# A change to a kernel

A Trainium2 kernel in Tile. Each change is traced through the code before it is run; then its result is given, and at the end why.

## The inputs

From the reference program:

~~~python
D_MODEL = 1024
BATCH = 1
SEQ = 512
DEPTH = 2
GRID_W = 64
CTX_LEN = 256
HEAD_DIM = 64
ROPE_FREQS = HEAD_DIM // 4
ROPE_THETA = 10000.0
Q_BLOCK = 128
EPS = 1e-6
ATTN_SCALE = HEAD_DIM ** -0.5
FOURIER_GROUP_DIM = 64
FOURIER_GROUPS = (3 * D_MODEL // 8) // FOURIER_GROUP_DIM
FOURIER_WIDTH = FOURIER_GROUPS * FOURIER_GROUP_DIM
DIFF_HEADS = D_MODEL // 256
DIFF_QK_WIDTH = DIFF_HEADS * 2 * HEAD_DIM
DIFF_V_DIM = 2 * HEAD_DIM
DIFF_V_WIDTH = DIFF_HEADS * DIFF_V_DIM
GQA_Q_HEADS = D_MODEL // 128
GQA_GROUP = 4
GQA_KV_HEADS = GQA_Q_HEADS // GQA_GROUP
GQA_Q_WIDTH = GQA_Q_HEADS * HEAD_DIM
GQA_KV_WIDTH = GQA_KV_HEADS * HEAD_DIM
CONV_WIDTH = 3 * D_MODEL // 8
CONV_KERNEL = 31
N_BRANCHES = 4
D_FF = 4 * D_MODEL
N_MOD = 6
KV_SIZES = (DIFF_QK_WIDTH, DIFF_V_WIDTH, GQA_KV_WIDTH, GQA_KV_WIDTH)
REST_SIZES = (FOURIER_WIDTH, DIFF_QK_WIDTH, GQA_Q_WIDTH, 2 * CONV_WIDTH, N_BRANCHES * D_MODEL)
KV_COLS = sum(KV_SIZES)
IN_COLS = KV_COLS + sum(REST_SIZES)
def setup_inputs(seed=0):
    out = dict(first_inputs(seed))
    for name, value in second_inputs(seed + 1).items():
        if name != "x":
            out[name + "_2"] = value
    return out
def setup_inputs(seed=0):
    import zlib
    import numpy as np
    out = dict(_drawn_inputs(seed))
    spreads = {}
    factors = {'g_pre_mix': 5.258,
     'g_post_mix': 5.6,
     'g_pre_mlp': 5.24,
     'g_post_mlp': 5.543,
     'q_norm': 8.0,
     'k_norm': 8.0,
     'diff_lambda': 6.058,
     'diff_subln': 8.0,
     'conv_dw_bias': 8.0,
     'conv_ln_g': 8.0,
     'conv_ln_b': 8.0,
     'norm_g_2': 3.197,
     'mla_q_a_norm_2': 8.0,
     'mla_kv_a_norm_2': 8.0,
     'mla_q_norm_2': 8.0,
     'mla_k_norm_2': 8.0,
     'swa_q_norm_2': 8.0,
     'swa_k_norm_2': 8.0,
     'swa_sinks_2': 200.0}
    for name, (base, spread) in spreads.items():
        noise = np.random.default_rng([zlib.crc32(name.encode()), seed]).standard_normal(out[name].shape)
        drawn = base * np.exp(spread * noise) if base else spread * noise
        out[name] = __import__('jax').numpy.asarray(drawn.astype(out[name].dtype))
    for name, factor in factors.items():
        out[name] = (out[name] * factor).astype(out[name].dtype)
    return out
~~~

## The kernel

This version passes the check below. Parts that the changes do not touch are left out, as marked.

~~~python
import itertools
import math
from collections import deque
from contextlib import ExitStack, contextmanager
import numpy as np
import concourse.bass as bass
import concourse.tile as tile
from concourse import mybir
from concourse._compat import with_exitstack
F32 = mybir.dt.float32
F32R = mybir.dt.float32r
BF16 = mybir.dt.bfloat16
# ... lines 13 to 20 left out
SEQ = 512
CTX = 256
# ... lines 23 to 72 left out
class Net:
    def __init__(self, ctx, tc, I, out):
        self.tc, self.nc, self.I, self.out = tc, tc.nc, I, out
        self.V, self.A, self.G, self.P = tc.nc.vector, tc.nc.scalar, tc.nc.gpsimd, tc.nc.tensor
        pool = lambda **k: ctx.enter_context(tc.tile_pool(**k))
        self.cp = pool(name="cp", bufs=1)
        self.wp = pool(name="wp", bufs=1)
        self.hp = pool(name="hp", bufs=8)
        self.dr = pool(name="dr", bufs=1, space=DRAM)
        self.nd = 0
    def mark(self, name):
        pass
    def dma(self, out, in_):
        self.nc.sync.dma_start(out=out, in_=in_)
    def split(self, hi, lo, src):
        self.A.copy(out=hi, in_=src)
        self.V.tensor_tensor(out=lo, in0=src, in1=hi.bitcast(F32), op=ALU.subtract)
    def split_by(self, hi, lo, src, g):
        self.A.activation(out=hi, in_=src, func=AF.Copy, scale=g)
        self.V.scalar_tensor_tensor(out=lo, in0=src, scalar=g, in1=hi.bitcast(F32), op0=ALU.mult, op1=ALU.subtract)
    def raw(self, shape, name="raw"):
        return self.wp.tile(shape, F32, tag="wr", name=name, bufs=NR)
    def wpiece(self, segs, nk, cols):
        raw = self.raw([128, nk, cols])
        for ap, off, n in segs:
            self.dma(raw[:, :, off:off + n], ap)
        h = self.wp.tile([128, nk, cols], F32R, tag="wh", name="wh", bufs=NW)
        l = self.wp.tile([128, nk, cols], F32R, tag="wl", name="wl", bufs=NW)
        self.split(h, l, raw)
        return h, l
    def mm3(self, out, items, first=True, last=True):
        n = len(items)
        mm = self.P.matmul
        for k, (lh, ll, rh, rl) in enumerate(items):
            mm(out=out, lhsT=lh, rhs=rh, start=first and k == 0, stop=False)
            mm(out=out, lhsT=lh, rhs=rl, start=False, stop=False)
            mm(out=out, lhsT=ll, rhs=rh, start=False, stop=last and k == n - 1)
    def mmps(self, cols=512, tag="mm"):
        return self.ps.tile([128, cols], F32, tag=tag, name=tag, bufs=self.pbufs[tag])
    @contextmanager
    def phase(self, name, **pbufs):
        with self.tc.tile_pool(name=name, bufs=1, reuse_waits="tile") as p, \
                self.tc.tile_pool(name="ps" + name, bufs=1, space=PSUM, reuse_waits="tile") as ps:
# ... lines 116 to 130 left out
    def weave(self, tasks, fills, depth):
        tasks, fills = deque(tasks), deque(fills)
        mt, ft = sum(t[2] for t in tasks), sum(f[1] for f in fills)
        md = fd = 0.0
        done, active = set(), []
        while tasks or active:
            while tasks and len(active) < depth and not set(tasks[0][3]) - done:
                active.append(tasks.popleft())
            assert active
            for t in list(active):
                if next(t[0], self) is self:
                    active.remove(t)
                    done.add(t[4])
                    continue
                md += t[2] / t[1]
                while fills and fd + fills[0][1] / 2 <= md * ft / mt:
                    f, c = fills.popleft()
                    fd += c
                    f()
        for f, _ in fills:
            f()
    def wview(self, w):
        return w.rearrange("(k p) f -> p k f", p=128)
    def dtile(self, shape, name):
        self.nd += 1
        nm = f"{name}{self.nd}"
        return self.dr.tile(shape, F32, tag=nm, name=nm)
    def consts(self):
        cp, I = self.cp, self.I
# ... lines 160 to 166 left out
        at = 0
# ... lines 168 to 186 left out
        self.V.tensor_copy(out=self.pc, in_=tp)
# ... lines 188 to 191 left out
        cp, I = self.c1, self.I
# ... lines 193 to 195 left out
        self.A.activation(out=t, in_=x, func=AF.Tanh, scale=0.5)
        self.V.scalar_tensor_tensor(out=t, in0=t, scalar=1.0, in1=x, op0=ALU.add, op1=ALU.mult)
        self.cst = cp.tile([128, 8, 32], F32, name="cst")
        self.V.memset(self.cst, 0.0)
        self.V.tensor_scalar(out=self.cst[:, :, 0:2], in0=t.rearrange("p (v k) -> p k v", v=2), scalar1=0.5, scalar2=None,
                             op0=ALU.mult)
# ... lines 202 to 208 left out
        self.V.tensor_copy(out=self.bcol, in_=tp)
    def setup2(self):
        cp, I = self.c1, self.I
# ... lines 212 to 229 left out
        pool, bufs = self.wm
# ... lines 231 to 255 left out
        pool, bufs = self.wm
        mr = pool.tile([128, 512], F32, tag="wm", name="mrow", bufs=bufs)
        self.A.copy(out=mr, in_=ps)
        return mr
    def mods_end(self, l, ch, mr, tag):
        I = self.I
        kind, half = ch // 2, ch % 2
# ... lines 263 to 278 left out
    def mods_gain(self, l, which, half):
        o = self.pc_off["g_pre_mix" if which == 0 else "g_pre_mlp"] + l * 8 + half * 4
        ks = slice(half * 4, half * 4 + 4)
        gv = self.pc[:, o:o + 4].unsqueeze(2).to_broadcast([128, 4, 2])
        self.V.scalar_tensor_tensor(out=self.modG[l][:, which, ks], in0=self.modc[l][:, 2 * which + 1, ks], scalar=1.0,
                                    in1=gv, op0=ALU.add, op1=ALU.mult)
# ... lines 285 to 287 left out
        cp, I, V, A = self.c1, self.I, self.V, self.A
# ... lines 289 to 294 left out
        V.tensor_scalar(out=self.qg, in0=qn, scalar1=0.125, scalar2=None, op0=ALU.mult)
# ... lines 296 to 310 left out
        V.tensor_tensor(out=lt[:, 4:6], in0=l4[:, :, 0], in1=l4[:, :, 1], op=ALU.mult)
        s2 = cp.tile([128, 2], F32, tag="ls", name="ls")
        V.tensor_reduce(out=s2, in_=lt[:, 4:6], axis=AX.X, op=ALU.add)
        A.activation(out=s2, in_=s2, func=AF.Exp)
        n = cp.tile([128, 1], F32, name=f"nlam{l}")
        V.tensor_scalar(out=n, in0=s2[:, 1:2], scalar1=s2[:, 0:1], scalar2=-lam_init, op0=ALU.subtract, op1=ALU.add)
        self.nlam[l] = n
        sb = cp.tile([128, 1], F32, name=f"sub{l}")
        V.tensor_scalar(out=sb, in0=self.col("diff_subln", l, 0, 1), scalar1=1.0 - lam_init, scalar2=None, op0=ALU.mult)
        self.sub[l] = sb
    def new_hT(self, pool, T, tag):
        gs = [[pool.tile([128, 4, T], F32R, tag=f"{tag}{p}", name=f"{tag}{p}", bufs=2) for _ in range(2)] for p in "hl"]
        return [[g[k // 4][:, k % 4] for k in range(KD)] for g in gs] + gs
    def norm_tile(self, pool, x, G, S, hT, t):
        A, V = self.A, self.V
        self.unit_rms(pool, x)
        ts = slice(t * 128, t * 128 + 128)
        for kk in range(2):
            tp = self.mmps(512, "tp")
            for q in range(4):
                self.transpose(tp[:, q * 128:q * 128 + 128], x[kk][:, q * 128:q * 128 + 128])
            f = x[kk].rearrange("p (k c) -> p k c", k=4)
            for q in range(4):
                k = 4 * kk + q
                src = tp[:, q * 128:q * 128 + 128]
                if S is None:
                    A.activation(out=f[:, q], in_=src, func=AF.Copy, scale=G(k))
                else:
                    A.activation(out=f[:, q], in_=src, func=AF.Identity, scale=G(k), bias=S(k))
            self.split(hT[2][kk][:, :, ts], hT[3][kk][:, :, ts], f)
# ... lines 341 to 348 left out
    def hview(self, tt, k):
        hT, t = (self.hx, tt) if tt < 4 else (self.hc, tt - 4)
        ts = slice(t * 128, t * 128 + 128)
        return hT[0][k][:, ts], hT[1][k][:, ts]
    def proj_nat(self, pieces, tt, c0, c1):
        ps = self.mmps(512)
# ... lines 355 to 359 left out
    def nat_pieces(self, wv, segs, nk=2):
# ... lines 361 to 378 left out
        for T, t0, yd in streams:
# ... lines 380 to 413 left out
        V = self.V
        t1 = ap.tile([128, n * 64], F32, tag="rt1", name="rt1", bufs=1)
        t2 = ap.tile([128, n * 64], F32, tag="rt2", name="rt2", bufs=1)
        V.tensor_tensor(out=t1.rearrange("p (s d) -> p s d", d=64), in0=src.rearrange("p (s d) -> p s d", d=64),
                        in1=cos.unsqueeze(1).to_broadcast([128, n, 64]), op=ALU.mult)
# ... lines 419 to 431 left out
    def put_k(self, U, tt, src):
        ks = slice(tt * 128, tt * 128 + 128)
# ... lines 434 to 436 left out
        V, A = self.V, self.A
        isq = tt < 4 or full
        c0 = 0 if isq else 128
        ps = self.proj_nat(pieces, tt, c0, 384)
# ... lines 441 to 461 left out
        self.A.activation(out=sq[:, :n * 64], in_=src, func=AF.Square)
        ss = ap.tile([128, 4], F32, tag="ss", name="ss", bufs=4)
        self.V.tensor_reduce(out=ss[:, :n], in_=sq[:, :n * 64].rearrange("p (h d) -> p h d", d=64), axis=AX.X, op=ALU.add)
# ... lines 465 to 467 left out
        V, A = self.V, self.A
        ps = self.proj_nat(pieces, tt, 0, 256)
# ... lines 470 to 486 left out
        V = self.V
        ps = self.proj_nat(pieces, tt, 0, 256)
# ... lines 489 to 508 left out
    def scores(self, q, k, k0, K, b):
        S = self.ps.tile([128, 1024], F32, tag="S", name="S", bufs=self.pbufs["S"])
# ... lines 511 to 518 left out
        self.V.tensor_reduce(out=st[:, 0:1], in_=S[:, :K], axis=AX.X, op=ALU.max, negate=True)
        E = ap.tile([128, 768], F32, tag="E", name="E", bufs=self.nE)
        self.A.activation(out=E[:, :K], in_=S[:, :K], func=AF.Exp, bias=st[:, 0:1], accum_out=st[:, 1:2])
        return E, st
    def p_transposed(self, ap, E, nkt, dst):
        for i in range((nkt + 2) // 3):
# ... lines 525 to 528 left out
            hi, lo = dst(i, n)
            self.split(hi, lo, tp[:, :n * 128].rearrange("p (k c) -> p k c", k=n))
    def attn_diff(self, ap, l, U, tt, yst):
        self.mark("adiff")
        V, A = self.V, self.A
# ... lines 534 to 538 left out
        V.reciprocal(out=r[:, 0:1], in_=s0[:, 1:2])
        V.reciprocal(out=r[:, 1:2], in_=s1[:, 1:2])
        V.scalar_tensor_tensor(out=r[:, 2:3], in0=r[:, 1:2], scalar=s0[:, 1:2], in1=self.nlam[l], op0=ALU.mult,
                               op1=ALU.mult)
        V.scalar_tensor_tensor(out=E0[:, :K], in0=E1[:, :K], scalar=r[:, 2:3], in1=E0[:, :K], op0=ALU.mult, op1=ALU.add)
        pts = []
        def dst(i, n):
            h, lo = [ap.tile([128, 3, 128], F32R, tag="PT", name="pt", bufs=self.nPT) for _ in range(2)]
# ... lines 547 to 549 left out
        O = self.mmps(256, "tp")
# ... lines 551 to 556 left out
        A.copy(out=o, in_=O[:, 128:256])
        V.tensor_tensor(out=o, in0=O[:, 0:128], in1=o, op=ALU.add)
        sq = ap.tile([128, 256], F32, tag="sq", name="osq", bufs=1)[:, :128]
        ss = ap.tile([128, 1], F32, tag="oss", name="oss", bufs=4)
        A.activation(out=sq, in_=o, func=AF.Square, scale=r[:, 0:1], accum_out=ss)
        rs = self.rstd(ap, ss, 128)
        V.tensor_scalar(out=o, in0=o, scalar1=r[:, 0:1], scalar2=rs, op0=ALU.mult, op1=ALU.mult)
# ... lines 564 to 566 left out
        A.activation(out=yst[:, t * 128:t * 128 + 128], in_=tp, func=AF.Copy, scale=self.sub[l])
    def attn_gqa(self, ap, KV, Q, tt, ysts):
        self.mark("agqa")
        V, A = self.V, self.A
# ... lines 571 to 575 left out
        for g in range(2):
# ... lines 577 to 584 left out
            O = self.mmps(256, "tp")
# ... lines 586 to 598 left out
        ps = self.mmps(512, tag)
# ... lines 600 to 604 left out
        for T, hT, gd, _ in streams:
            ps = self.tproj1(pc, hT, T)
            g = ap.tile([128, T], F32, tag="gt", name="gt", bufs=self.ngt)
            self.A.activation(out=g, in_=ps[:, :T], func=AF.Tanh, scale=0.5)
            self.dma(gd[br][f], g)
    def conv_item(self, ap, l, wv, f, streams):
        self.mark("convp")
        pcs = [self.wcols(wv, UC0 + o + f * 128) for o in (0, 384)]
        V = self.V
        vs = []
        for T, hT, _, cyd in streams:
# ... lines 616 to 618 left out
            t = ap.tile([128, T], F32, tag="gt", name="gt", bufs=self.ngt)
# ... lines 620 to 623 left out
        for (T, hT, _, cyd), v in zip(streams, vs):
# ... lines 625 to 633 left out
    def phase_A(self, l, full, dx, dc):
        tc = self.tc
        wv = self.wview(self.I["w_in"][l])
        with self.phase("F", mm=5, tp=2) as fp:
            self.fourier(fp, wv, [(SEQ, 0, dx["y"])] + ([(CTX, 4, dc["y"])] if full else []))
        self.nq, self.nv, self.nE, self.nPT, self.ngt = 12, 11, 3, 6, 2
        streams = [(SEQ, self.hx, dx["g"], dx["cy"])] + ([(CTX, self.hc, dc["g"], dc["cy"])] if full else [])
        with self.phase("A", S=2, tp=2, mm=2) as ap:
# ... lines 642 to 649 left out
            gates = [(lambda br=br, f=f: self.gate_item(ap, l, wv, br, f, streams)) for br in range(4) for f in range(8)]
# ... lines 651 to 667 left out
            for u in range(6):
                steps = {}
                if u < 3:
                    nxt = self.new_unit(ap)
                    pcs = self.nat_pieces(wv, self.diff_segs(u + 1))
# ... lines 673 to 686 left out
                yst = {}
                for tt in toks:
                    if tt in qt:
                        s = 0 if tt < 4 else 1
                        if s not in yst:
                            n = 1 if u < 4 else 2
                            yst[s] = [ap.tile([128, CTX if s else SEQ], F32, tag="yst", name="yst", bufs=3) for _ in range(n)]
# ... lines 694 to 697 left out
                        if tt in (3, 5):
                            yd = (dc if s else dx)["y"]
# ... lines 700 to 714 left out
    def big(self, bp, T=512, dt=F32, name="big"):
        return bp.tile([128, T], dt, tag="big", name=name, bufs=self.nbig)
    def bigs(self, bp, n, T, dt, name):
        per = 512 // T
        ts = [self.big(bp, 512, dt, name) for _ in range((n + per - 1) // per)]
        return [ts[i // per][:, i % per * T:i % per * T + T] for i in range(n)]
    def half_split(self, bp, z, T):
        h, lo = self.bigs(bp, 2, T, F32R, "ys")
        self.A.activation(out=h, in_=z, func=AF.Copy, scale=0.5)
        self.V.scalar_tensor_tensor(out=lo, in0=z, scalar=0.5, in1=h.bitcast(F32), op0=ALU.mult, op1=ALU.subtract)
        return h, lo
    def load_split(self, bp, src, T):
        r = bp.tile([128, T], F32, tag="gt", name="yr", bufs=self.ngt)
        self.dma(r, src)
        h, lo = self.bigs(bp, 2, T, F32R, "ys")
        self.split(h, lo, r)
        return h, lo
    def conv_norm(self, bp, streams):
        V, A = self.V, self.A
# ... lines 734 to 738 left out
        for S, t in [(S, t) for S in streams for t in range(S["T"] // 128)] + [(None, None)]:
            self.mark("convout")
            if S is not None:
                y = S["cy"]
                tp = self.mmps(384, "tp")
                ts = slice(t * 128, t * 128 + 128)
# ... lines 745 to 763 left out
    def conv_act(self, bp, l, S):
        V, T = self.V, S["T"]
        out = []
        for f in range(3):
            z = S["cy"][f]
            t = bp.tile([128, T], F32, tag="gt", name="gt", bufs=self.ngt)
            V.tensor_scalar(out=z, in0=z, scalar1=self.col("conv_ln_g", l, f, 3), scalar2=self.col("conv_ln_b", l, f, 3),
                            op0=ALU.mult, op1=ALU.add)
            self.A.activation(out=t, in_=z, func=AF.Tanh, scale=0.5)
            V.scalar_tensor_tensor(out=z, in0=t, scalar=1.0, in1=z, op0=ALU.add, op1=ALU.mult)
            out.append(self.half_split(bp, z, T))
        return out
    def merge_pair(self, bp, wb, fp, br, streams, ys, tick):
        V = self.V
        nk = len(ys[0])
        bw = self.wpiece([(wb[:, :, fp * 256:fp * 256 + 256], 0, 256)], nk, 256)
        for S, y in zip(streams, ys):
            T, m = S["T"], S["m"]
            if fp >= len(m):
                m.append(self.bigs(bp, 2, T, F32, "m"))
            for f in range(2):
                i = 2 * fp + f
                fs = slice(f * 128, f * 128 + 128)
                g = bp.tile([128, T], F32, tag="gt", name="gt", bufs=self.ngt)
                self.dma(g, S["d"]["g"][br][i])
                pb = self.mmps(512)
                self.mm3(pb[:, :T], [(bw[0][:, k, fs], bw[1][:, k, fs], y[k][0], y[k][1]) for k in range(nk)])
                o = m[fp][f] if br == 0 else g
                V.scalar_tensor_tensor(out=o, in0=g, scalar=1.0, in1=pb[:, :T], op0=ALU.add, op1=ALU.mult)
                if br:
                    V.tensor_tensor(out=m[fp][f], in0=m[fp][f], in1=g, op=ALU.add)
                tick()
                self.mark("merge")
    def out_chunk(self, bp, wv, ys, o, first, last, tick=lambda: None):
        nk = len(ys[0])
        def piece(half, j):
            return self.wpiece([(wv[:, 2 * j:2 * j + 2, half * 512:half * 512 + 512], 0, 512)], 2, 512)
        def block(s, t, half, pcs):
            ps = self.mmps(512, "ac")
            ts = slice(t * 128, t * 128 + 128)
            self.mm3(ps, [(ys[s][k][0][:, ts], ys[s][k][1][:, ts], pcs[k // 2][0][:, k % 2], pcs[k // 2][1][:, k % 2])
                          for k in range(nk)])
            if first:
                first(s, t, half, ps)
            else:
                self.V.tensor_tensor(out=o[s][t][half], in0=ps, in1=o[s][t][half], op=ALU.add)
            tick()
        pairs = [(s, t) for s in range(len(ys)) for t in range(ys[s][0][0].shape[1] // 128)]
        if last is None:
            for half in range(2):
                pcs = [piece(half, j) for j in range(nk // 2)]
                for s, t in pairs:
                    block(s, t, half, pcs)
        else:
            pcs = [[piece(half, j) for j in range(nk // 2)] for half in range(2)]
            for s, t in pairs:
                for half in range(2):
                    block(s, t, half, pcs[half])
                last(s, t)
    def post_rows(self, bp, row, gpost):
        out = []
        for h in range(2):
            hs = slice(h * 512, h * 512 + 512)
            a = self.big(bp, 512, F32, "gb")
            b = bp.tile([128, 512], F32, tag="gt", name="gp", bufs=self.ngt)
# ... lines 829 to 831 left out
            out.append(a)
        return out
    def post_tile(self, bp, S, t, o, gb):
        A, V = self.A, self.V
# ... lines 836 to 840 left out
        rs = slice(t * 128, t * 128 + 128)
        x = []
        for h in range(2):
            hs = slice(h * 512, h * 512 + 512)
            x.append(self.big(bp, 512, F32, "xr"))
            self.dma(x[h], S["src"][rs, hs])
            V.scalar_tensor_tensor(out=o[h], in0=o[h], scalar=r, in1=gb[h], op0=ALU.mult, op1=ALU.mult)
            V.tensor_tensor(out=x[h], in0=x[h], in1=o[h], op=ALU.add)
            self.dma(S["dst"][rs, hs], x[h])
        self.norm_tile(bp, x, *S["norm"], S["hT"], t)
    def mixer_B(self, bp, l, streams, tick=lambda: None, mid=lambda: None):
        self.mark("merge")
        for S in streams:
            S["m"] = []
        for br, (wn, a, b) in enumerate((("w_br_fourier", 0, 3), ("w_br_diff", 3, 7), ("w_br_gqa", 7, 11), ("w_br_conv", 0, 0))):
            if br < 3:
                ys = [[self.load_split(bp, S["d"]["y"][k], S["T"]) for k in range(a, b)] for S in streams]
            else:
                ys = yc
# ... lines 860 to 862 left out
            for fp in range(4):
                self.merge_pair(bp, wb, fp, br, streams, ys, tick)
                if 4 * br + fp >= 1:
                    next(cit, None)
                    self.mark("merge")
# ... lines 868 to 870 left out
        self.mark("wout")
        o = [[[None, None] for _ in range(S["T"] // 128)] for S in streams]
        wv = self.wview(self.I["w_out"][l])
# ... lines 874 to 876 left out
        for c in range(2):
# ... lines 878 to 880 left out
            self.out_chunk(bp, wv[:, 4 * c:4 * c + 4], mt, o, None if c else first,
                           (lambda s, t: self.post_tile(bp, streams[s], t, o[s][t], gbs[s])) if c else None)
    def out_rows(self, bp, l, which, streams):
        gbs = []
        for S in streams:
            v = S["vec"]
            gbs.append(self.post_rows(bp, self.modrow[l][which][v:v + 1, :],
                                      self.I[("g_post_mix", "g_post_mlp")[which]][l:l + 1, :]))
            S["hT"] = self.new_hT(*S["hpool"])
        return gbs
    def mlp(self, bp, l, streams, tick=lambda: None, tail=lambda: None):
        self.mark("mlp")
        w1 = self.wview(self.I["w_ff1"][l])
        w2 = self.wview(self.I["w_ff2"][l])
        o = [[[None, None] for _ in range(S["T"] // 128)] for S in streams]
        hT = [S["hT"] for S in streams]
        V, A = self.V, self.A
# ... lines 898 to 900 left out
        def ff1(c):
            hid = [[] for _ in streams]
            for g in range(2):
                c0 = c * 512 + g * 256
                pcs = [self.wpiece([(w1[:, 4 * j:4 * j + 4, c0:c0 + 256], 0, 256)], 4, 256) for j in range(2)]
                for f in range(2):
                    fs = slice(f * 128, f * 128 + 128)
                    for s, S in enumerate(streams):
                        T = S["T"]
                        ps = self.tproj(pcs, fs, hT[s], T, self.mmps(512))
                        r = bp.tile([128, T], F32, tag="gt", name="gt", bufs=self.ngt)
# ... lines 912 to 915 left out
                        hid[s].append((a, b))
                    tock()
            return hid
        def tock():
            tick()
            self.mark("mlp")
        pend = None
        for c in range(8):
            hid = ff1(c)
            if pend is not None:
# ... lines 926 to 928 left out
        self.mark("mlp")
# ... lines 930 to 933 left out
    def load_unit(self, bp, src, xT):
        x = bp.tile([128, D], F32, tag="x0", name="x0", bufs=4)
        self.dma(x, src)
        x = [x[:, 0:512], x[:, 512:]]
        self.unit_rms(bp, x)
        for kk in range(2):
            tp = self.mmps(512, "tp")
# ... lines 941 to 943 left out
    def modulate(self, xT, k, G):
        for t0, t1, hT, (g, s) in ((0, 4, self.hx, G[0]), (4, 6, self.hc, G[1])):
            x = xT[:, t0:t1, k]
            hi, lo = [h[k].rearrange("p (t c) -> p t c", c=128) for h in hT[:2]]
            self.A.activation(out=hi, in_=x, func=AF.Identity, scale=g(k), bias=s(k))
            self.V.tensor_scalar(out=x, in0=x, scalar1=g(k), scalar2=s(k), op0=ALU.mult, op1=ALU.add)
            self.V.tensor_tensor(out=lo, in0=x, in1=hi.bitcast(F32), op=ALU.subtract)
    def first_block(self):
        tc, I = self.tc, self.I
        self.nbig, self.ngt = 37, 3
        x_in = I["x"].rearrange("b s d -> (b s) d")
        c_in = I["ctx"].rearrange("b s d -> (b s) d")
        def dset(T):
            return {"y": [self.dtile([128, T], "yd") for _ in range(11)], "cy": [self.dtile([128, T], "cyd") for _ in range(3)],
                    "g": [[self.dtile([128, T], "gd") for _ in range(8)] for _ in range(4)]}
        dx, dc = dset(SEQ), dset(CTX)
        xs = [self.dtile([SEQ, D], "xs") for _ in range(4)]
        cs = [self.dtile([CTX, D], "cs") for _ in range(2)]
        hxp, hcp = (self.hp, SEQ, "hx"), (self.hcp, CTX, "hc")
        with self.phase("N", mm=3, tp=4) as bp:
# ... lines 964 to 966 left out
            def chunk(ch, w):
                self.mark("mods")
                ps = self.mmps(512)
# ... lines 970 to 976 left out
            self.hx, self.hc = self.new_hT(*hxp), self.new_hT(*hcp)
            xT = bp.tile([128, 6, KD, 128], F32, name="xT")
            chunk(0, w)
            for n, ch in enumerate((2, 1, 3)):
                self.mark("norm0")
# ... lines 982 to 984 left out
                if n != 1:
                    self.mods_gain(0, 0, n // 2)
                    self.mark("norm0")
                    G = [self.modGS(0, 0, v) for v in range(2)]
# ... lines 989 to 993 left out
        self.ngt = 3
        with self.phase("B", mm=3, ac=3, tp=2) as bp:
            self.wm = (bp, 2)
            X = {"T": SEQ, "vec": 0, "src": x_in, "dst": xs[0], "norm": self.modGS(0, 1, 0), "hpool": hxp, "d": dx}
            C = {"T": CTX, "vec": 1, "src": c_in, "dst": cs[0], "norm": self.modGS(0, 1, 1), "hpool": hcp, "d": dc}
# ... lines 999 to 1006 left out
            X["next"] = {"src": xs[0], "dst": xs[1], "norm": self.modGS(1, 0, 0)}
            C["next"] = {"src": cs[0], "dst": cs[1], "norm": self.modGS(1, 0, 1)}
            its = itertools.chain(self.mods_stream(0, (10, 11), "tp"), self.mods_stream(1, range(12), "tp"))
            self.mlp(bp, 0, [X, C], lambda: next(its, None), tail)
        self.hx, self.hc = X["hT"], C["hT"]
        self.phase_A(1, False, dx, None)
        self.ngt = 3
        with self.phase("B", mm=3, ac=3, tp=2) as bp:
            X.update({"src": xs[1], "dst": xs[2], "norm": self.modGS(1, 1, 0)})
            self.mixer_B(bp, 1, [X])
            X["next"] = {"src": xs[2], "dst": xs[3], "norm": ((lambda k: self.col("norm_g_2", 0, k, 8)), None)}
            self.mlp(bp, 1, [X])
        self.hx = X["hT"]
        return xs[3]
    def second_consts(self, cp):
        I = self.I
        self.identR = cp.tile([128, 128], F32R, name="identR")
        self.A.copy(out=self.identR, in_=self.ident)
# ... lines 1025 to 1027 left out
        self.A.copy(out=self.causR, in_=cr)
# ... lines 1029 to 1034 left out
        for l in range(DEPTH):
# ... lines 1036 to 1048 left out
            self.g2.append(d)
# ... lines 1050 to 1054 left out
            self.gc.append(g)
# ... lines 1056 to 1065 left out
    def rope2(self, ap, x, tab, n):
# ... lines 1067 to 1073 left out
        V.tensor_tensor(out=x, in0=x, in1=tm, op=ALU.add)
    def head_norm(self, ap, src, n, d, extra=None):
        sq = ap.tile([128, 384], F32, tag="sq", name="sq", bufs=1)
        sv = sq[:, :n * d].rearrange("p (h d) -> p h d", d=d)
        self.A.activation(out=sv, in_=src, func=AF.Square)
        ss = ap.tile([128, 6], F32, tag="ss", name="ss", bufs=6)
        self.V.tensor_reduce(out=ss[:, :n], in_=sv, axis=AX.X, op=ALU.add)
        if extra is not None:
            self.G.tensor_tensor(out=ss[:, :n], in0=ss[:, :n], in1=extra.to_broadcast([128, n]), op=ALU.add)
            d += 32
        return self.rstd(ap, ss[:, :n], d, n)
    def layer2(self, l, yd, zd, gd, xsrc, xdst, norm):
        I = self.I
        wv = self.wview(I["w_in_2"][l])
        self.nk2, self.nq2, self.nE2, self.nP2, self.ngt = 2, 4, 4, 4, 4
        with self.phase("A2", S=2, tp=2, O=1, mm=1, fl=2) as ap:
            conv, gates = self.fill2(ap, l, wv, zd, gd)
            with self.tc.tile_pool(name="M2", bufs=1, reuse_waits="tile") as mp:
                B = {"mp": mp}
                tasks = []
                def start():
                    B["p1"] = self.nat_pieces(wv, [(0, 416)])
                    B["qlT"] = mp.tile([128, 2, 2, 512], F32R, tag="qlT", name="qlT", bufs=1)
                    B["kvT"] = mp.tile([128, 2, 512], F32R, tag="kvT", name="kvT", bufs=1)
                    B["kr"] = mp.tile([128, 4, 32], F32, tag="kr", name="kr", bufs=1)
                    B["krs"] = mp.tile([128, 4], F32, tag="krs", name="krs", bufs=1)
                def weights():
                    wq = self.wview(I["mla_w_qb_2"][l])
                    B["pq"] = [self.wpiece([(wq[:, k:k + 1, :], 0, 768)], 1, 768) for k in range(2)]
                    B["pk"] = self.wpiece([(self.wview(I["mla_w_kvb_2"][l]), 0, 1024)], 1, 1024)
                for t in range(4):
                    tasks.append((self.mla_latent(ap, l, t, B, start if t == 0 else None), 2, 5.4, [], f"lat{t}"))
                for half in range(2):
                    qk = [(self.mla_qk(ap, l, half, t, B, weights if half == 0 and t == 0 else None), 4, 3.2, ["lat3"],
                           f"qk{half}{t}") for t in range(4)]
                    at = [[(self.attn_mla(ap, half, i, hd, B, yd), 3, 0.5 + 0.4 * i, [f"qk{half}{i}"], f"at{half}{i}{hd}")
                           for hd in range(4)] for i in range(4)]
                    tasks += qk[:2] + at[0] + [qk[2]] + at[1] + [qk[3]] + at[2] + at[3]
                self.weave(tasks, [f(mp) for f in conv] + gates[:4], 2)
            with self.tc.tile_pool(name="B2", bufs=1, reuse_waits="tile") as bp:
                B["mp"] = bp
                tasks = []
# ... lines 1116 to 1139 stand in the diff
            self.mark("wout2")
            y, g = src(k)
            z = ap.tile([128, 512], F32, tag="gt", name="z", bufs=self.ngt)
            self.dma(z, y)
            if g is not None:
# ... lines 1145 to 1172 stand in the diff
        if start:
            start()
        qlT, kvT, kr, krs = B["qlT"], B["kvT"], B["kr"], B["krs"]
        ts = slice(t * 128, t * 128 + 128)
        ps = self.proj_nat(B["p1"], t, 0, 416)
        sq = ap.tile([128, 384], F32, tag="sq", name="sq", bufs=1)
        ss = ap.tile([128, 6], F32, tag="ss", name="ss", bufs=6)
        A.activation(out=sq[:, 0:256], in_=ps[:, 0:256], func=AF.Square, accum_out=ss[:, 0:1])
# ... lines 1181 to 1185 left out
        A.activation(out=qn[:, 0:256], in_=ps[:, 0:256], func=AF.Copy, scale=rq)
        A.activation(out=qn[:, 256:384], in_=ps[:, 256:384], func=AF.Copy, scale=rk)
        V.tensor_copy(out=kr[:, t], in_=ps[:, 384:416])
        self.rope2(ap, kr[:, t:t + 1], g2["tab"][:, t, 2:4], 1)
        yield
        self.mark("mlaproj")
        tp = self.mmps(384, "tp")
        for j in range(3):
            self.transpose(tp[:, j * 128:j * 128 + 128], qn[:, j * 128:j * 128 + 128])
        for j in range(3):
            g = self.col("mla_q_a_norm_2", l, j, 2) if j < 2 else self.col("mla_kv_a_norm_2", l, 0, 1)
            hi, lo = (qlT[:, j, 0, ts], qlT[:, j, 1, ts]) if j < 2 else (kvT[:, 0, ts], kvT[:, 1, ts])
            self.split_by(hi, lo, tp[:, j * 128:j * 128 + 128], g)
        yield
    def mla_qk(self, ap, l, half, t, B, weights):
        V, A, g2 = self.V, self.A, self.g2[l]
        self.mark("mlaqk")
# ... lines 1203 to 1205 left out
        if t == 0:
            B["kT", half] = [B["mp"].tile([128, 4, 512], F32R, tag="k2", name="k2", bufs=self.nk2) for _ in range(2)]
            B["vt", half] = B["mp"].tile([128, 4, 4, 128], F32R, tag="v2", name="v2", bufs=2)
        kT, vt = B["kT", half], B["vt", half]
        ts = slice(t * 128, t * 128 + 128)
        ps = self.mmps(512)
        cs = slice(half * 384, half * 384 + 384)
        self.mm3(ps[:, :384], [(qlT[:, k, 0, ts], qlT[:, k, 1, ts], pq[k][0][:, 0, cs], pq[k][1][:, 0, cs])
# ... lines 1214 to 1219 left out
        yield
        self.mark("mlaqk")
        ps = self.mmps(512)
        cs = slice(half * 512, half * 512 + 512)
        self.mm3(ps, [(kvT[:, 0, ts], kvT[:, 1, ts], pk[0][:, 0, cs], pk[1][:, 0, cs])])
# ... lines 1225 to 1229 left out
        V.tensor_tensor(out=kn[:, :, 64:96], in0=kr[:, t:t + 1].to_broadcast([128, 4, 32]),
                        in1=r.unsqueeze(2).to_broadcast([128, 4, 32]), op=ALU.mult)
        yield
        self.mark("mlaqk")
        q = B["q", half, t] = ap.tile([128, 2, 4, 128], F32R, tag="q2", name="q2", bufs=self.nq2)
        for n, src, hi, lo in ((0, qn, q[0:96, 0], q[0:96, 1]), (1, kn, kT[0][0:96, :, ts], kT[1][0:96, :, ts])):
            tp = self.mmps(512, "tp")
            for h in range(4):
# ... lines 1238 to 1256 stand in the diff
        q, kT, vt = B["q", half, i], B["kT", half], B["vt", half]
        K = (i + 1) * 128
        S = self.mmps(512, "S")
        for n, (u, v) in enumerate(((0, 0), (0, 1), (1, 0))):
            P.matmul(out=S[:, :K], lhsT=q[0:96, u, hd], rhs=kT[v][0:96, hd, :K], start=n == 0, stop=False)
        P.matmul(out=S[:, K - 128:K], lhsT=self.identR, rhs=self.causR, start=False, stop=True)
        st = ap.tile([128, 3], F32, tag="st", name="st", bufs=8)
# ... lines 1264 to 1267 left out
        A.activation(out=E[:, :K], in_=E[:, :K], func=AF.Copy, scale=st[:, 2:3])
        yield
        self.mark("amla")
        tp = self.mmps(512, "tp")
# ... lines 1272 to 1275 left out
        self.split(ph[:, :i + 1], pl[:, :i + 1], tp[:, :K].rearrange("p (k c) -> p k c", c=128))
        yield
        self.mark("amla")
        if hd == 0:
            B["O"] = self.mmps(512, "O")
        O = B["O"]
        for k in range(i + 1):
            for m, p in enumerate((ph, pl)):
# ... lines 1284 to 1290 stand in the diff
        self.mark("swaproj")
        if t == 0:
            B["sp"] = self.nat_pieces(wv, [(2976 + 384 * part, 384)])
            if part:
                B["sk"] = [B["mp"].tile([128, 2, 512], F32R, tag="k2", name="k2s", bufs=self.nk2) for _ in range(2)]
                B["sv"] = B["mp"].tile([128, 4, 2, 128], F32R, tag="v2", name="v2s", bufs=1)
        ts = slice(t * 128, t * 128 + 128)
        ps = self.proj_nat(B["sp"], t, 0, 384)
# ... lines 1299 to 1309 left out
        yield
        self.mark("swaproj")
        tp = self.mmps(384, "tp")
        for j in range(3):
            self.transpose(tp[:, j * 128:j * 128 + 128], qn[:, 2 * j:2 * j + 2].rearrange("p h d -> p (h d)"))
        gq, gk = self.gc[l][:, 2:3], self.gc[l][:, 3:4]
        if part == 0:
            q = B["sq", t] = ap.tile([128, 2, 4, 128], F32R, tag="q2", name="q2", bufs=self.nq2)
            self.split_by(q[:, 0, 0:3], q[:, 1, 0:3], tp.rearrange("p (j c) -> p j c", j=3), gq)
        else:
            q, kT = B["sq", t], B["sk"]
            self.split_by(q[:, 0, 3], q[:, 1, 3], tp[:, 0:128], gq)
# ... lines 1322 to 1328 stand in the diff
        w = 256 - lo
        ks = slice((i + 1) * 128 - w, (i + 1) * 128)
        E = []
        for b in range(2):
            self.mark("aswa")
            S = self.ps.tile([128, 2, 256], F32, tag="S", name="S", bufs=self.pbufs["S"])
            for a in range(2):
                h = 4 * g + 2 * a + b
                for n, (u, v) in enumerate(((0, 0), (0, 1), (1, 0))):
                    P.matmul(out=S[:, a, lo:], lhsT=q[64 * b:64 * b + 64, u, h // 2], rhs=kT[64 * b:64 * b + 64, v, ks],
                             start=n == 0, stop=False)
                P.matmul(out=S[:, a, lo:], lhsT=self.identR, rhs=self.swabR[:, h, lo:], start=False, stop=True)
            st = ap.tile([128, 10], F32, tag="sst", name="sst", bufs=4)
            ns = g2["swa_sinks_2"][:, 4 * g + 2 * b:4 * g + 2 * b + 2]
            V.tensor_reduce(out=st[:, 0:2], in_=S[:, :, lo:], axis=AX.X, op=ALU.max, negate=True)
            V.tensor_tensor(out=st[:, 2:4], in0=st[:, 0:2], in1=ns, op=ALU.min)
            e = ap.tile([128, 2, 256], F32, tag="E", name="E", bufs=self.nE2)
            for a in range(2):
                A.activation(out=e[:, a, lo:], in_=S[:, a, lo:], func=AF.Exp, bias=st[:, 2 + a:3 + a],
                             accum_out=st[:, 4 + a:5 + a])
            V.tensor_tensor(out=st[:, 6:8], in0=st[:, 2:4], in1=ns, op=ALU.subtract)
            A.activation(out=st[:, 6:8], in_=st[:, 6:8], func=AF.Exp)
            V.tensor_tensor(out=st[:, 8:10], in0=st[:, 4:6], in1=st[:, 6:8], op=ALU.add)
            V.reciprocal(out=st[:, 8:10], in_=st[:, 8:10])
            V.tensor_tensor(out=e[:, :, lo:], in0=e[:, :, lo:], in1=st[:, 8:10].unsqueeze(2).to_broadcast([128, 2, w]),
                            op=ALU.mult)
            E.append(e)
            yield
        blocks = [0, 1] if i else [1]
        pts = []
        for bk in blocks:
            self.mark("aswa")
            tp = self.mmps(512, "tp")
            for hd in range(4):
                self.transpose(tp[:, hd * 128:hd * 128 + 128], E[hd % 2][:, hd // 2, bk * 128:bk * 128 + 128])
            ph = ap.tile([128, 4, 128], F32R, tag="PT", name="ph", bufs=self.nP2)
            pl = ap.tile([128, 4, 128], F32R, tag="PT", name="pl", bufs=self.nP2)
            pts.append((ph.rearrange("p h c -> p (h c)"), pl.rearrange("p h c -> p (h c)")))
            self.split(*pts[-1], tp)
            yield
        self.mark("aswa")
        O = self.mmps(512, "O")
# ... lines 1371 to 1377 stand in the diff
        def proj(c0):
            self.mark("fill2")
            return self.tproj1(self.wcols(wv, c0), self.hx, SEQ, "fl")
        def gtile():
            return ap.tile([128, 512], F32, tag="gt", name="gt", bufs=self.ngt)
        def silu2(ps):
            t, p = gtile(), gtile()
            A.activation(out=t, in_=ps, func=AF.Tanh, scale=0.5)
            A.copy(out=p, in_=ps)
            V.scalar_tensor_tensor(out=t, in0=t, scalar=1.0, in1=p, op0=ALU.add, op1=ALU.mult)
            return t
        conv, gates = [], []
        for f in range(4):
            ch = {}
            def i_h(mp, f=f, ch=ch):
                p = proj(928 + 128 * f)
                ch["h"] = mp.tile([128, 512], F32, tag="ch", name="ch", bufs=1)
                A.copy(out=ch["h"], in_=p)
            def i_c(mp, f=f, ch=ch):
                p = proj(1952 + 128 * f)
                u = mp.tile([128, 514], F32, tag="cu", name="cu", bufs=1)
# ... lines 1399 to 1405 left out
                for j in range(1, 3):
                    V.scalar_tensor_tensor(out=y, in0=u[:, j:j + 512], scalar=wcol[j], in1=y, op0=ALU.mult, op1=ALU.add)
            def i_b(mp, f=f, ch=ch):
                p = gtile()
                A.copy(out=p, in_=proj(1440 + 128 * f))
                V.tensor_tensor(out=ch["h"], in0=p, in1=ch["h"], op=ALU.mult)
            def i_g(mp, f=f, ch=ch):
                s = silu2(proj(2464 + 128 * f))
                V.tensor_tensor(out=s, in0=s, in1=ch["h"], op=ALU.mult)
                self.dma(zd[f], s)
# ... lines 1416 to 1428 stand in the diff
            for l in range(DEPTH):
                norm = ((lambda k: self.col("norm_g_2", 1, k, 8)), None) if l == 0 else None
                self.layer2(l, yd, zd, gd, xsrc if l == 0 else xm, xm if l == 0 else self.out, norm)
@with_exitstack
def tile_net(ctx, tc, I, out, dbg=None):
    net = Net(ctx, tc, I, out)
    if dbg == "b2":
        net.ngt = 3
        net.hx = net.new_hT(net.hp, SEQ, "hx")
        with net.phase("B", mm=3, ac=3, tp=2) as bp:
            net.consts()
            for t in range(4):
                x = bp.tile([128, D], F32, tag="x0", name="x0", bufs=4)
                net.dma(x, I["xb"][t * 128:t * 128 + 128, :])
                net.norm_tile(bp, [x[:, 0:512], x[:, 512:]], lambda k: net.col("norm_g_2", 0, k, 8), None, net.hx, t)
        net.second_block(I["xb"])
        return net
    with tc.tile_pool(name="c1", bufs=1) as c1, tc.tile_pool(name="hc", bufs=8) as hcp:
# ... lines 1447 to 1460 left out
def kernel(**inputs):
# ... lines 1462 to 1466 left out
    I = {n: nc.dram_tensor(n, a.shape, mybir.dt.from_np(a.dtype), kind="ExternalInput").ap() for n, a in arrays.items()}
    out = nc.dram_tensor("out", (SEQ, D), F32, kind="ExternalOutput").ap()
# ... lines 1469 to 1471 left out
    return r.results[0]["out"].reshape(1, SEQ, D)
~~~

## The check

Each version is built for the chip and then run in the instruction-level simulator with its race detector on. The run must end, and the outputs must be finite and agree with the reference within bounds. A version can fail by a data race, a semaphore race, a deadlock, NaN or inf, wrong values, a read of memory that it has not written, or a refusal by the build. The simulator fills memory that was never written with NaN and refuses most reads of bytes that still belong to an earlier tile. Tile gives a tile its slot at its first write; tiles of one tag take their slots in the order in which the code first writes them, while other ready work may be reordered; a deadlock over slots is found when the kernel is built.

## Change 1, to the kernel above

~~~diff
--- before.py
+++ after.py
@@ -1116,24 +1116,59 @@
                 for part in range(2):
                     for t in range(4):
                         tasks.append((self.swa_qk(ap, l, wv, part, t, B), 2, 4.5, [], f"sw{part}{t}"))
-                for g in range(2):
-                    for i in range(4):
-                        tasks.append((self.attn_swa(ap, l, g, i, B, yd), 5, 3.2, [f"sw1{i}"], f"as{g}{i}"))
                 o = [[None, None] for _ in range(4)]
+                left = [6] * 4
                 wo = self.wview(I["w_out_2"][l])
-                fills = self.out2(ap, bp, wo[:, 4:8], o, lambda k: (zd[k], None), xsrc, None)
-                fills += self.out2(ap, bp, wo[:, 0:4], o, lambda k: (yd[k], gd[k]), None, None)
-                self.weave(tasks, gates[4:] + fills, 2)
-                if norm:
-                    self.hx = self.new_hT(self.hp, SEQ, "hx")
                 def last(t):
                     for half in range(2):
                         self.dma(xdst[t * 128:t * 128 + 128, half * 512:half * 512 + 512], o[t][half])
                     if norm:
-                        self.norm_tile(bp, o[t], *norm, self.hx, t)
-                for f, _ in self.out2(ap, bp, wo[:, 8:12], o, lambda k: (yd[4 + k], gd[4 + k]), None, last):
-                    f()
-    def out2(self, ap, bp, wv, o, src, xsrc, last):
+                        if "hx" not in B:
+                            B["hx"] = self.new_hT(self.hp, SEQ, "hx")
+                        self.norm_tile(bp, o[t], *norm, B["hx"], t)
+                for i in range(4):
+                    for g in range(2):
+                        tasks.append((self.attn_swa(ap, l, g, i, B), 5, 3.2, [f"sw1{i}"], f"as{g}{i}"))
+                    tasks.append((self.swa_out(ap, bp, wo[:, 8:12], i, B, gd[1], o, left, last), 3, 5.2, [f"as0{i}", f"as1{i}"],
+                                  f"ob{i}"))
+                fills = self.out2(ap, bp, wo[:, 4:8], o, left, last, lambda k: (zd[k], None), xsrc)
+                fills += self.out2(ap, bp, wo[:, 0:4], o, left, last, lambda k: (yd[k], gd[0][k]), None)
+                self.weave(tasks, gates[4:] + fills, 2)
+                if norm:
+                    self.hx = B["hx"]
+    def out_block(self, t, half, items, o, left, last, x0=None):
+        self.mark("wout2")
+        ps = self.mmps(512, "fl")
+        self.mm3(ps, items)
+        if x0 is not None:
+            o[t][half] = x0()
+        self.V.tensor_tensor(out=o[t][half], in0=ps, in1=o[t][half], op=ALU.add)
+        left[t] -= 1
+        if not left[t]:
+            last(t)
+    def out_pieces(self, wv, half):
+        return [self.wpiece([(wv[:, 2 * j:2 * j + 2, half * 512:half * 512 + 512], 0, 512)], 2, 512) for j in range(2)]
+    def swa_out(self, ap, bp, wv, t, B, gd, o, left, last):
+        self.mark("wout2")
+        if t == 0:
+            B["wo"] = [self.out_pieces(wv, half) for half in range(2)]
+        g = ap.tile([128, 4, 128], F32, tag="gt", name="g", bufs=self.ngt)
+        self.dma(g, gd[:, :, t * 128:t * 128 + 128].rearrange("k p c -> p k c"))
+        h, lo = [bp.tile([128, 4, 128], F32R, tag="ys", name="ys", bufs=8) for _ in range(2)]
+        for j in range(2):
+            y = B["y", j, t]
+            ks = slice(2 * j, 2 * j + 2)
+            self.V.tensor_tensor(out=y, in0=y, in1=g[:, ks], op=ALU.mult)
+            self.A.activation(out=h[:, ks], in_=y, func=AF.Copy, scale=0.5)
+            self.V.scalar_tensor_tensor(out=lo[:, ks], in0=y, scalar=0.5, in1=h[:, ks].bitcast(F32), op0=ALU.mult,
+                                        op1=ALU.subtract)
+        yield
+        for half in range(2):
+            pcs = B["wo"][half]
+            self.out_block(t, half, [(h[:, k], lo[:, k], pcs[k // 2][0][:, k % 2], pcs[k // 2][1][:, k % 2]) for k in range(4)],
+                           o, left, last)
+            yield
+    def out2(self, ap, bp, wv, o, left, last, src, xsrc):
         V = self.V
         ys, pcs = [], {}
         def prep(k):
@@ -1145,28 +1180,23 @@
                 gt = ap.tile([128, 512], F32, tag="gt", name="g", bufs=self.ngt)
                 self.dma(gt, g)
                 V.tensor_tensor(out=z, in0=z, in1=gt, op=ALU.mult)
-            h, lo = [bp.tile([128, 512], F32R, tag="ys", name="ys", bufs=9) for _ in range(2)]
+            h, lo = [bp.tile([128, 512], F32R, tag="ys", name="ys", bufs=8) for _ in range(2)]
             self.A.activation(out=h, in_=z, func=AF.Copy, scale=0.5)
             V.scalar_tensor_tensor(out=lo, in0=z, scalar=0.5, in1=h.bitcast(F32), op0=ALU.mult, op1=ALU.subtract)
             ys.append((h, lo))
         def block(t, half):
-            self.mark("wout2")
             if half not in pcs:
-                pcs[half] = [self.wpiece([(wv[:, 2 * j:2 * j + 2, half * 512:half * 512 + 512], 0, 512)], 2, 512)
-                             for j in range(2)]
+                pcs[half] = self.out_pieces(wv, half)
             ts = slice(t * 128, t * 128 + 128)
-            ps = self.mmps(512, "fl")
-            self.mm3(ps, [(ys[k][0][:, ts], ys[k][1][:, ts], pcs[half][k // 2][0][:, k % 2], pcs[half][k // 2][1][:, k % 2])
-                          for k in range(4)])
-            if xsrc is not None:
-                x = o[t][half] = bp.tile([128, 512], F32, tag="o", name="o", bufs=8)
+            def x0():
+                x = bp.tile([128, 512], F32, tag="o", name="o", bufs=8)
                 self.dma(x, xsrc[t * 128:t * 128 + 128, half * 512:half * 512 + 512])
-            V.tensor_tensor(out=o[t][half], in0=ps, in1=o[t][half], op=ALU.add)
-            if last and half:
-                last(t)
-        items = [(lambda k=k: prep(k), 0.1) for k in range(4)]
-        order = [(t, h) for t in range(4) for h in range(2)] if last else [(t, h) for h in range(2) for t in range(4)]
-        return items + [(lambda t=t, h=h: block(t, h), 2.6) for t, h in order]
+                return x
+            self.out_block(t, half, [(ys[k][0][:, ts], ys[k][1][:, ts], pcs[half][k // 2][0][:, k % 2],
+                                      pcs[half][k // 2][1][:, k % 2]) for k in range(4)],
+                           o, left, last, x0 if xsrc is not None else None)
+        return [(lambda k=k: prep(k), 0.1) for k in range(4)] + [
+            (lambda t=t, h=h: block(t, h), 2.6) for h in range(2) for t in range(4)]
     def mla_latent(self, ap, l, t, B, start):
         V, A, g2 = self.V, self.A, self.g2[l]
         self.mark("mlaproj")
@@ -1238,19 +1268,12 @@
                 self.transpose(tp[0:96, h * 128:h * 128 + 128], src[:, h])
             self.split_by(hi, lo, tp[0:96].rearrange("p (h c) -> p h c", h=4), self.gc[l][0:96, n:n + 1])
             yield
-    def pv_out(self, ap, O, B, i, yd, o):
-        if i == 0:
-            B["y"] = ap.tile([128, 2, 512], F32, tag="yst", name="yst", bufs=1)
-        y = B["y"]
+    def pv_out(self, ap, O, y):
         tmp = ap.tile([64, 512], F32, tag="ot", name="ot", bufs=1)
         self.A.copy(out=tmp, in_=O[64:128])
         for b in range(2):
-            self.V.tensor_tensor(out=y[64 * b:64 * b + 64, :, i * 128:i * 128 + 128],
-                                 in0=O[0:64].rearrange("p (a b c) -> p a b c", a=2, b=2)[:, :, b],
+            self.V.tensor_tensor(out=y[64 * b:64 * b + 64], in0=O[0:64].rearrange("p (a b c) -> p a b c", a=2, b=2)[:, :, b],
                                  in1=tmp.rearrange("p (a b c) -> p a b c", a=2, b=2)[:, :, b], op=ALU.add)
-        if i == 3:
-            for a in range(2):
-                self.dma(yd[o + a], y[:, a])
     def attn_mla(self, ap, half, i, hd, B, yd):
         V, A, P = self.V, self.A, self.P
         self.mark("amla")
@@ -1284,7 +1307,12 @@
                 P.matmul(out=O[:, hd * 128:hd * 128 + 128], lhsT=vt[:, k, hd], rhs=p[:, k],
                          start=k == 0 and m == 0, stop=k == i and m == 1)
         if hd == 3:
-            self.pv_out(ap, O, B, i, yd, 2 * half)
+            if i == 0:
+                B["y"] = B["mp"].tile([128, 2, 512], F32, tag="yst", name="yst", bufs=1)
+            self.pv_out(ap, O, B["y"][:, :, i * 128:i * 128 + 128])
+            if i == 3:
+                for a in range(2):
+                    self.dma(yd[2 * half + a], B["y"][:, a])
         yield
     def swa_qk(self, ap, l, wv, part, t, B):
         V = self.V
@@ -1322,7 +1350,7 @@
             for g in range(2):
                 self.split_by(kT[g][:, 0, ts], kT[g][:, 1, ts], tp[:, 128 + g * 128:256 + g * 128], gk)
         yield
-    def attn_swa(self, ap, l, g, i, B, yd):
+    def attn_swa(self, ap, l, g, i, B):
         V, A, P, g2 = self.V, self.A, self.P, self.g2[l]
         q, kT, vt = B["sq", i], B["sk"][g], B["sv"]
         lo = 0 if i else 128
@@ -1371,7 +1399,8 @@
         for bk, pt in zip(blocks, pts):
             for m, p in enumerate(pt):
                 P.matmul(out=O, lhsT=vt[:, i - 1 + bk, g], rhs=p, start=bk == blocks[0] and m == 0, stop=bk == 1 and m == 1)
-        self.pv_out(ap, O, B, i, yd, 4 + 2 * g)
+        y = B["y", g, i] = B["mp"].tile([128, 2, 128], F32, tag="ysw", name="ysw", bufs=4)
+        self.pv_out(ap, O, y)
         yield
     def fill2(self, ap, l, wv, zd, gd):
         V, A = self.V, self.A
@@ -1416,13 +1445,14 @@
             conv += [lambda mp, i=i: (lambda: i(mp), 5.2) for i in (i_h, i_c, i_b, i_g)]
         for k in range(8):
             def i_s(k=k):
-                self.dma(gd[k], silu2(proj((416 if k < 4 else 3744 - 512) + 128 * k)))
+                self.dma(gd[0][k] if k < 4 else gd[1][k - 4], silu2(proj((416 if k < 4 else 3744 - 512) + 128 * k)))
             gates.append((i_s, 5.2))
         return conv, gates
     def second_block(self, xsrc):
         tc = self.tc
         xm = self.dtile([SEQ, D], "xm")
-        yd, gd = [[self.dtile([128, SEQ], "yd2") for _ in range(8)] for _ in range(2)]
+        yd, gd0 = [[self.dtile([128, SEQ], "yd2") for _ in range(4)] for _ in range(2)]
+        gd = (gd0, self.dtile([4, 128, SEQ], "gd2"))
         zd = [self.dtile([128, SEQ], "zd") for _ in range(4)]
         with tc.tile_pool(name="c2", bufs=1) as cp:
             self.second_consts(cp)
~~~

### Trace

1. The diff in order.
 - layer2: task order becomes per token `as0i`, `as1i`, `ob{i}`. A counter `left = [6] * 4` and `last` move in front, and `B["hx"]` is created lazily (tags hxh, hxl).
 - `out_block`: PSUM tag "fl", tile `o[t][half]`, `left[t]`.
 - `swa_out`: tags "gt", "ys" (2 tiles), pieces "wr"/"wh"/"wl" in `B["wo"]`, DRAM `gd[1]`.
 - `out2`: "ys" bufs go 9 -> 8, `x0` closure, tag "o".
 - `pv_out`, `attn_mla`: "yst" moves from ap to the mp pool.
 - `attn_swa`: new tag "ysw", bufs 4, replaces the round trip through yd[4..7].
 - `fill2`, `second_block`: gd becomes a pair, four tiles and one [4,128,SEQ] tile; yd has 4 tiles.

2. Space. "yst" is 2*512*4 = 4 KiB and leaves ap. M2 gains 4 KiB, net 0. B2 gains "ysw" 4 * 1 KiB and loses one "ys" of 2 KiB, net 4 - 4 - 2 = -2 KiB. `g`, [128,4,128], is 2 KiB and fits the "gt" slot. No growth.

3. Pacing of `weave`. Task cost: 8*4.5 + 8*3.2 + 4*5.2 = 36 + 25.6 + 20.8 = 82.4. Fill cost: gates[4:] 4*5.2 = 20.8, and each out2 0.4 + 8*2.6 = 21.2, together 63.2. The ratio is 0.767. A fill of cost c is issued when fd + c/2 <= 0.767*md.

4. Is `gd[1]` written before `swa_out` reads it? The last gate needs 15.6 + 2.6 = 18.2, so md >= 23.7. The eight sw tasks alone bring md to 36, and `ob0` starts after them. The four DMAs into `gd[1][0..3]` precede the read in the code, and Tile tracks the tile. Closed. `zd`, `yd` and `gd[0]` were written in the M2 weave.

5. Is `o[t][half]` set before `swa_out` adds to it? In the first out2, preps end at fd = 21.2. Block (t0,h0) needs md >= 22.5/0.767 = 29.3; (t3,h0) needs 30.3/0.767 = 39.5; (t0,h1) has fd = 31.6, so it needs 32.9/0.767 = 42.9. `as00` and `as10` each yield 4 times for i = 0 (two b, one block, one end) at 0.64, so md = 36 + 5.12 = 41.12 when both finish. Then `ob0` and `as01` become active. The first part of `ob0` gives md = 42.85, 32.87 < 32.9, so no fill. `as01` gives 43.49, and block (t0,h1) is issued. `ob0` half 0 follows, md = 45.23 (34.69); the next fill needs 34.2 + 1.3 = 35.5, which is not reached. `as01` then gives 45.87 (35.18), still below. `ob0` half 1 runs next. Both `o[0][0]` and `o[0][1]` are set by then, so no None operand. Block (t1,h1) is issued only after `ob0` half 1.

6. The "ys" slots over the same interval. The first out2's four preps, issued around md 27 to 28, take `h, lo = [bp.tile([128, 512], F32R, tag="ys", name="ys", bufs=8) for _ in range(2)]` four times: 8 tiles, all 8 slots. Every block reads all four k (`for k in range(4)`), so none of these is released before block (t3,h1), the last. That block has fd = 39.4, needs md >= 40.7/0.767 = 53.1, and is far behind `ob0` in the code.
 `ob0` writes two more tiles of that tag in its first part (`self.A.activation(out=h[:, ks], ...)`) at md 41. Its `h` would be tile 9 of 8 slots. It must wait for block (t3,h1) of the first out2.

7. Can the scheduler move blocks (t1..t3,h1) ahead of `ob0`? Their data do not depend on `ob0`: they touch `o[1..3][1]`. Each one takes `ps = self.mmps(512, "fl")`, though, and `ob0` half 0 takes the same tag through the same `out_block`. Code order of "fl" tiles: (t0,h1), ob0 half 0, ob0 half 1, (t1,h1), and so on. Tiles of one tag are first written in code order. The first write of ob0 half 0's "fl" tile is the matmul with `lhsT=h[:, 0]`, which needs `h`. So (t1,h1) cannot write its "fl" tile before `h` exists.
 The cycle: `h` of ob0 waits for a ys slot; the slot waits for (t3,h1); (t3,h1)'s "fl" tile waits behind ob0 half 0's "fl" tile; that waits for `h`. Two "fl" bufs do not help, because the order, not the count, holds it.

8. Does the cycle depend on the pace estimate? A safe place for `ob0` would be after (t3,h1) and before the second out2 fills the slots. Between md 41 and 53 that is not reached: ob0 finishes issuing near md 48. Small changes of a yield count in hidden lines shift md by less than that gap. The later `ob` tasks meet the second out2, whose 8 ys tiles recreate the same overlap.

9. Weight slots. `B["wo"]` keeps 4 "wh" tiles until `ob3`, while each out2 half needs 2 more, 6 at once. NW is in left-out lines, so this cannot be settled.

10. "ysw": tiles for (0,0), (1,0), (0,1), (1,1) fill 4 slots; `ob0` frees two before `as02` needs one, apart from the cycle above. Partition starts 0 and 64 in `pv_out` are on 32-partition boundaries. Its add takes one PSUM input (`O`) and one SBUF input (`tmp`), which respects VectorE's limit of one PSUM tensor input that the Trainium skill gives in "PSUM — Partial Sum Buffer".

11. `last(t)` and new hx. For t0, left reaches 0 in the second out2's (t0,h1) at md >= 54.1/0.767 = 70.5, after all gates and sw tasks that read the old hx. `self.hx` is replaced only after `weave`. The stores of `o` precede `norm_tile`'s in-place change, and Tile orders them. Closed.

12. Weighing. Producers, shapes and space close. The slot cycle of steps 6 and 7 does not rest on a chance schedule, since it follows from code order and the tag rules, and it would be found while the kernel is built. The expected end is a deadlock over the "ys" slots against the "fl" order.

Verdict before the run: it deadlocks (chance of passing: 7 in 100).

### Result

The version deadlocked.

~~~text
DeadlockException: Deadlock detected!
Tile wh_28632 (needed by I-28634, InstTensorCopy from kernel.py::88) is waiting for a slot of tag 'wh' (without tag= or offset=, a tile's tag is its name) of pool 'wp' (bufs=6); all of that tag's slots are held by wh_28258, wh_28264, wh_28270, wh_28276, wh_28312, wh_28318.
Tile ys_28282 (needed by I-28285, InstActivation from kernel.py::1162) is waiting for a slot of tag 'ys' (without tag= or offset=, a tile's tag is its name) of pool 'B2' (bufs=8); all of that tag's slots are held by ys_27986, ys_27987, ys_27992, ys_27993, ys_27998, ys_27999, ys_28004, ys_28005.
Tile raw_28892 (needed by I-28893, InstDMACopy from kernel.py::86) is waiting for a slot of tag 'wr' of pool 'wp' (bufs=3); all of that tag's slots are held by raw_28630, raw_28636, raw_28886.
Tile g_28603 (needed by I-28604, InstDMACopy from kernel.py::86) is waiting for a slot of tag 'gt' of pool 'A2' (bufs=4); all of that tag's slots are held by z_28560, z_28569, z_28578, z_28601.
Tile ysw_28707 (needed by I-28710, InstTensorTensor from kernel.py::1275) is waiting for a slot of tag 'ysw' (without tag= or offset=, a tile's tag is its name) of pool 'B2' (bufs=4); all of that tag's slots are held by ysw_28243, ysw_28251, ysw_28425, ysw_28509.
Tile O_28770 (needed by I-28771, InstMatmult from kernel.py::1401) is waiting for a slot of tag 'O' (without tag= or offset=, a tile's tag is its name) of pool 'psA2' (bufs=1); all of that tag's slots are held by O_28702.
If the tiles on a line above must be live at the same time, raise bufs= for their tag or give some of them another tag.
  line 1499, in kernel: with tile.TileContext(nc) as tc:
~~~

## Trying a fix

Steps 6 and 7 found this: ys_28282 is the `h` of `ob0` in `swa_out`, and the eight holders ys_27986 to ys_28005 are the first `out2`'s. The six wh holders are the four of `B["wo"]` and that `out2`'s half 1 pair, stalled behind it.

~~~diff
--- before.py
+++ after.py
@@ -1155,5 +1155,5 @@
         g = ap.tile([128, 4, 128], F32, tag="gt", name="g", bufs=self.ngt)
         self.dma(g, gd[:, :, t * 128:t * 128 + 128].rearrange("k p c -> p k c"))
-        h, lo = [bp.tile([128, 4, 128], F32R, tag="ys", name="ys", bufs=8) for _ in range(2)]
+        h, lo = [ap.tile([128, 4, 128], F32R, tag="PT", name="yo", bufs=self.nP2) for _ in range(2)]
         for j in range(2):
             y = B["y", j, t]
~~~

Only `out2` uses `ys` now, eight tiles at a time. The `PT` slots have the same shape, so space does not grow. `ob{i}` issues both halves before `as0{i+1}` reaches its first `PT` tile, so at most four are live. The four `B["wo"]` tiles plus one `out2` pair fill the six wh slots exactly. A hidden count or a value fault masked by the deadlock remains the risk, a modest one. Chance of passing: 84 in 100.

The patched version passed the check.

The run confirms that taking `h, lo` off tag `ys` ends the deadlock; the patched version was not run on a chip. It cures the fault and keeps the whole change. It gives up some freedom: `as0{i+1}` may have to wait for a `PT` slot until `ob{i}` has read its `h` and `lo`. The margin of four rests on weave depth 2 and the yield counts.

## Why change 1 failed

The deciding rule comes from the check: tiles of one tag are first written in code order, so a stalled `fl` tile holds back every later one, however many slots there are. Before the change, the token outputs came from a third `out2` run after the weave. Each group's `ys` tiles were then followed in code order by that group's own blocks, with no other task's `ys` tile between them. The message reports the full `ys` tag and its eight holders; that the `fl` order keeps those holders from being released is read from the code.

On a chip. The build stops while the instructions are being ordered, so no program exists and nothing reaches a chip.

The trace in hindsight. The trace's verdict was right. Steps 6 and 7 decided it. The recount agrees: tasks 82.4, fills 63.2, 32.87 just under 32.9, (t0,h1) issued at md 43.49, and (t3,h1) due at 53.1. The printed ids fit step 5: `ys_28282` comes before `wh_28312`. One number in step 6 is off: the four preps become due at md 27.2 to 27.6, but md moves in steps of 2.25 there, from 27.0 to 29.25, so they are issued at 29.25. They still come before `ob0`, and the cycle is the same.

Step 9 rested on a left-out line. The message gives bufs=6 for `wh`, which holds the four `B["wo"]` tiles and one pair, and the patched version passes with the same demand, so that doubt closes. Step 8's claim that later `ob` tasks would meet the same overlap was not run.

To carry over. When a woven task takes tiles from a tag that another group fills and holds until its last block, write out the first writes in issue order for that tag and for every other tag both share. Look for a holder whose last read queues behind the newcomer.
